# A change to a kernel

A Trainium2 kernel in raw Bass for eight cores. Each change is traced through the code before it is run; then its result is given, and at the end why.

## The inputs

From the reference program:

~~~python
D_MODEL = 1024
BATCH = 8
SEQ = 4096
DEPTH = 2
MIX_WIDTH = D_MODEL
DIFF_HEADS = 4
DIFF_QK_DIM = 64
DIFF_V_DIM = 2 * DIFF_QK_DIM
DIFF_ROT_DIM = DIFF_QK_DIM // 4
ROPE_THETA = 500000.0
MLA_HEADS = 4
MLA_Q_RANK = 256
MLA_KV_RANK = 128
MLA_NOPE_DIM = 128
MLA_ROPE_DIM = 64
MLA_QK_DIM = MLA_NOPE_DIM + MLA_ROPE_DIM
MLA_V_DIM = 128
MLA_ROPE_THETA = 10000.0
DIFF_QK_COLS = DIFF_HEADS * 2 * DIFF_QK_DIM
DIFF_V_COLS = DIFF_HEADS * DIFF_V_DIM
IN_SPLITS = [
    DIFF_QK_COLS,
    2 * DIFF_QK_COLS,
    2 * DIFF_QK_COLS + DIFF_V_COLS,
    2 * DIFF_QK_COLS + DIFF_V_COLS + MLA_Q_RANK,
    2 * DIFF_QK_COLS + DIFF_V_COLS + MLA_Q_RANK + MLA_KV_RANK,
]
IN_COLS = IN_SPLITS[-1] + MLA_ROPE_DIM
OUT_COLS = DIFF_HEADS * DIFF_V_DIM + MLA_HEADS * MLA_V_DIM
D_FF = 2816
N_EXPERTS = 8
TOP_K = 2
D_FF_EXPERT = D_FF // TOP_K
N_DENSE_LAYERS = (DEPTH + 1) // 2
N_MOE_LAYERS = DEPTH // 2
Q_BLOCK = 128
NORM_EPS = 1e-6
def setup_inputs(seed: int = 0) -> dict:
    key = jax.random.key(seed)
    ks = jax.random.split(key, 24)
    f32 = jnp.float32
    def nrm(k, shape, scale):
        return jax.random.normal(k, shape, f32) * scale
    def gain(k, shape):
        return 1.0 + 0.02 * jax.random.normal(k, shape, f32)
    return {
        "x": nrm(ks[0], (BATCH, SEQ, D_MODEL), 1.0),
        "attn_norm_g": gain(ks[1], (DEPTH, D_MODEL)),
        "w_in": nrm(ks[2], (DEPTH, D_MODEL, IN_COLS), D_MODEL ** -0.5),
        "diff_q_norm_g": gain(ks[3], (DEPTH, DIFF_QK_DIM)),
        "diff_k_norm_g": gain(ks[4], (DEPTH, DIFF_QK_DIM)),
        "diff_lambda": nrm(ks[5], (DEPTH, 4, DIFF_QK_DIM), 0.1),
        "diff_subln_g": gain(ks[6], (DEPTH, DIFF_V_DIM)),
        "mla_q_ln_g": gain(ks[7], (DEPTH, MLA_Q_RANK)),
        "w_uq": nrm(ks[8], (DEPTH, MLA_Q_RANK, MLA_HEADS * MLA_QK_DIM), MLA_Q_RANK ** -0.5),
        "mla_kv_ln_g": gain(ks[9], (DEPTH, MLA_KV_RANK)),
        "w_ukv": nrm(ks[10], (DEPTH, MLA_KV_RANK, MLA_HEADS * (MLA_NOPE_DIM + MLA_V_DIM)), MLA_KV_RANK ** -0.5),
        "mla_qk_norm_g": gain(ks[11], (DEPTH, 2, MLA_QK_DIM)),
        "w_o": nrm(ks[12], (DEPTH, OUT_COLS, D_MODEL), OUT_COLS ** -0.5),
        "ffn_norm_g": gain(ks[13], (DEPTH, D_MODEL)),
        "dense_w_gate": nrm(ks[14], (N_DENSE_LAYERS, D_MODEL, D_FF), D_MODEL ** -0.5),
        "dense_w_up": nrm(ks[15], (N_DENSE_LAYERS, D_MODEL, D_FF), D_MODEL ** -0.5),
        "dense_w_down": nrm(ks[16], (N_DENSE_LAYERS, D_FF, D_MODEL), D_FF ** -0.5),
        "router_w": nrm(ks[17], (N_MOE_LAYERS, D_MODEL, N_EXPERTS), D_MODEL ** -0.5),
        "moe_w_gate": nrm(ks[18], (N_MOE_LAYERS, N_EXPERTS, D_MODEL, D_FF_EXPERT), D_MODEL ** -0.5),
        "moe_w_up": nrm(ks[19], (N_MOE_LAYERS, N_EXPERTS, D_MODEL, D_FF_EXPERT), D_MODEL ** -0.5),
        "moe_w_down": nrm(ks[20], (N_MOE_LAYERS, N_EXPERTS, D_FF_EXPERT, D_MODEL), D_FF_EXPERT ** -0.5),
    }
~~~

## The kernel

This version passes the check below. Parts that the changes do not touch are left out, as marked.

~~~python
# ... lines 1 to 3 stand in the diff
import ml_dtypes
import concourse.bass as bass
import concourse.mybir as mybir
# ... lines 7 to 12 stand in the diff
S = 4096
D = 1024
NT = S // 128
DEPTH = 2
EPS = 1e-6
# ... lines 18 to 23 stand in the diff
    def __init__(self, h):
        self.h = h
        self.v = 0
class Slot:
    __slots__ = ("wr", "rd")
    def __init__(self):
        self.wr = []
        self.rd = []
class KB:
    def __init__(self, depth=DEPTH, stop_after=None, debug=False):
        self.depth = depth
        self.stop_after = stop_after
        self.debug = debug
        nc = self.nc = bass.Bass("TRN2", target_bir_lowering=False)
        self.E = dict(pe=nc.tensor, dve=nc.vector, act=nc.scalar, pool=nc.gpsimd, sp=nc.sync)
        self.csem = {k: nc.alloc_semaphore("c_" + k) for k in ("pe", "dve", "act", "pool")}
        self.ccnt = dict.fromkeys(self.csem, 0)
# ... lines 41 to 47 stand in the diff
        self.uid = 0
        self.const_s = None
        self.log = [] if debug else None
    def sig(self, e, ins):
        self.ccnt[e] += 1
        ins.then_inc(self.csem[e], 1)
        if self.log is not None:
            self.log.append(("inc", e, self.csem[e].num, 1))
        return (self.csem[e], self.ccnt[e])
    def wait(self, e, toks):
        for tok in toks:
            sem, v = tok
            key = (e, sem.num)
            if self.waited.get(key, 0) >= v:
                continue
            self.waited[key] = v
            self.E[e].wait_ge(sem, v)
            if self.log is not None:
                self.log.append(("wait", e, sem.num, v))
    def _deps(self, e, reads, writes):
        toks = []
        for s in reads:
            toks.extend(s.wr)
        for s in writes:
            toks.extend(s.rd)
            toks.extend(s.wr)
        self.wait(e, toks)
    def _commit(self, tok, reads, writes):
        for s in reads:
            if s is not self.const_s:
                s.rd.append(tok)
        for s in writes:
            s.wr = [tok]
            s.rd = []
    def op(self, e, fn, reads=(), writes=()):
        self._deps(e, reads, writes)
        ins = fn(self.E[e])
        tok = self.sig(e, ins)
        self._commit(tok, reads, writes)
        return tok
    def dsem(self):
        d = self.dsems[self.dptr]
        self.dptr += 1
        return d
    def dma(self, q, out, in_, ds, reads=(), writes=(), **kw):
        self._deps(q, reads, writes)
        ins = self.E[q].dma_start(out=out, in_=in_, **kw)
        ins.then_inc(ds.h, 16)
        ds.v += 16
        if self.log is not None:
            self.log.append(("dma", q, ds.h.num, 16))
# ... lines 99 to 104 stand in the diff
        ins = None
        for (o, l, r, st, sp) in mms:
            ins = self.nc.tensor.matmul(o, lhsT=l, rhs=r, start=st, stop=sp)
        tok = self.sig("pe", ins)
        self._commit(tok, reads, [bs])
        return tok
    def tr_group(self, bank_i, trs, ident, reads=()):
        bs = self.bank_s[bank_i]
        self._deps("pe", reads, [bs])
        ins = None
        for (o, i) in trs:
            ins = self.nc.tensor.transpose(out=o, in_=i, identity=ident)
        tok = self.sig("pe", ins)
        self._commit(tok, reads, [bs])
        return tok
    def barrier(self):
        toks = [(self.csem[c], self.ccnt[c]) for c in self.csem if self.ccnt[c] > 0]
        toks += [(d.h, d.v) for d in self.dsems + self.swsems if d.v > 0]
        for e in self.E:
            self.wait(e, toks)
    def begin_phase(self):
# ... lines 126 to 131 stand in the diff
    def end_phase(self):
        self.barrier()
        self.stack.close()
        self.stack = None
    def sb(self, name, shape, dt):
        self.uid += 1
        return self.stack.enter_context(self.nc.sbuf_tensor("%s_%d" % (name, self.uid), shape, dt))
# ... lines 139 to 149 left out
    def bank_bf(self, i):
        return self.banks[i][:].bitcast(BF16)
    def build(self):
# ... lines 153 to 173 left out
        self.mwg = din("moe_w_gate", [8, D, FFE])
        self.mwu = din("moe_w_up", [8, D, FFE])
        self.mwd = din("moe_w_down", [8, FFE, D])
# ... lines 177 to 180 left out
        xr = self.xr = self.y
        kind = "ExternalOutput" if self.debug else "Internal"
        def dscr(name, shape, dt):
            return nc.dram_tensor(name, shape, dt, kind=kind).ap()
# ... lines 185 to 189 left out
        self.b_win = dscr("b_win", [DEPTH, D, INC], BF16)
        self.b_wuq = dscr("b_wuq", [DEPTH, 256, 768], BF16)
        self.b_wukv = dscr("b_wukv", [DEPTH, 128, 1024], BF16)
        self.b_wo = dscr("b_wo", [DEPTH, D, D], BF16)
# ... lines 194 to 202 stand in the diff
        self.ones_b = A("ones_b", [128, 128], BF16)
        self.sc_attn = A("sc_attn", [128, DEPTH, 8], F32)
        self.sc_ffn = A("sc_ffn", [128, DEPTH, 8], F32)
        self.sc_qln = A("sc_qln", [128, DEPTH, 2], F32)
# ... lines 207 to 210 left out
        self.gm = A("gm", [128, DEPTH, 2, 192], F32)
        self.lamt = A("lamt", [128, DEPTH, 256], F32)
        self.lamw = A("lamw", [128, 8], F32)
        self.neglam = A("neglam", [128, DEPTH], F32)
# ... lines 215 to 221 stand in the diff
        self.setup_wjobs()
        self.dkeep = self.dptr
        if self.log is not None:
            snap = {self.csem[c].num: self.ccnt[c] for c in self.csem}
            snap.update({d.h.num: d.v for d in self.dsems + self.swsems + [self.xinit]})
            self.log.append(("snapshot", snap))
        for l in range(self.depth):
            self.phase1(l)
            if self.stop_after == "p1_%d" % l:
                return self.finish()
            self.phase2(l)
            if self.stop_after == "p2_%d" % l:
                return self.finish()
# ... lines 235 to 241 stand in the diff
    def finish(self):
        self.barrier()
        return self.nc
    def setup_consts(self):
        nc = self.nc
        cs = self.const_s
        ds = self.dsem()
        toks = []
        def ld(out, in_, **kw):
            ins = nc.sync.dma_start(out=out, in_=in_, **kw)
            ins.then_inc(ds.h, 16)
            ds.v += 16
        self.xinit = self.dsem()
# ... lines 255 to 266 left out
        nc.vector.wait_ge(ds.h, ds.v)
        nc.gpsimd.wait_ge(ds.h, ds.v)
        nc.scalar.wait_ge(ds.h, ds.v)
        V = nc.vector
        sv = self.csem["dve"]
        def vop(ins):
            self.ccnt["dve"] += 1
            ins.then_inc(sv, 1)
            V.wait_ge(sv, self.ccnt["dve"])
        def aop(ins):
            self.ccnt["act"] += 1
            ins.then_inc(self.csem["act"], 1)
            nc.scalar.wait_ge(self.csem["act"], self.ccnt["act"])
            V.wait_ge(self.csem["act"], self.ccnt["act"])
        vop(V.tensor_copy(out=self.ident_b[:], in_=self.ident_f[:]))
# ... lines 282 to 290 left out
        for l in range(DEPTH):
# ... lines 292 to 296 left out
            nc.scalar.wait_ge(sv, self.ccnt["dve"])
# ... lines 298 to 307 left out
            vop(V.tensor_scalar(out=self.negM[:, l, 0:1], in0=self.gmax[:, 4:5], scalar1=float(-math.sqrt(64.0)),
                                scalar2=None, op0=ALU.mult))
            vop(V.tensor_scalar(out=self.negM[:, l, 1:2], in0=self.gmax[:, 5:6], scalar1=float(-math.sqrt(192.0)),
                                scalar2=None, op0=ALU.mult))
# ... lines 312 to 324 stand in the diff
        self.w_bd = [self.dsem() for _ in range(NB)]
        self.w_nb = NB
        self.wjobs = []
        self.wnext = 0
# ... lines 329 to 332 left out
        def add(src, dst, R, C, sc):
            ncs = 1 if C <= CM else 2
            cw = C // ncs
            for c in range(R // 128):
                for j in range(ncs):
# ... lines 338 to 343 stand in the diff
            add(self.w_ukv[l], self.b_wukv[l], 128, 1024, lambda c, l=l: self.sc_kvln[:, l, c:c + 1])
            self.wtags["attn%d" % l] = len(self.wjobs)
            add(self.w_o[l], self.b_wo[l], D, D, lambda c, l=l: self.sc_wo[:, l, c:c + 1])
            self.wtags["wo%d" % l] = len(self.wjobs)
        attn(0)
        add(self.dwg, self.b_dwg, D, 2816, lambda c: self.sc_ffn[:, 0, c:c + 1])
        add(self.dwu, self.b_dwu, D, 2816, lambda c: self.sc_ffn[:, 0, c:c + 1])
        add(self.dwd, self.b_dwd, 2816, D, one)
        self.wtags["ffn0"] = len(self.wjobs)
# ... lines 353 to 361 stand in the diff
        for ent in self.wcastq:
            (i, dst, C, call) = ent
            if call > upto:
# ... lines 365 to 390 left out
        for _ in range(n):
# ... lines 392 to 399 left out
    def pump_until(self, tag, engs=("dve", "act")):
        tgt = self.wtags[tag]
        while self.wnext < tgt:
            self.pump(1, engs)
        self.wcall += 1
        self._wstage_store(self.wcall)
        self._wstage_cast(self.wcall, engs)
        self._wstage_store(self.wcall)
        self.wait("sp", [(d.h, d.v) for d in self.w_bd if d.v > 0])
    def gpump(self, rounds, engs=("dve", "act")):
        for _ in range(rounds):
# ... lines 411 to 419 left out
        sq, sq_s, ssg, ssg_s, lg, lg_s, rsg, rsg_s, tmp, tmp_s, xr_, xr_s, ac, ac_s, sw, sw_s = W_
# ... lines 421 to 458 left out
        tok = self.op("pool", lambda p: p.tensor_tensor(out=dst_rot, in0=ac3, in1=sw3, op=ALU.add),
                      reads=[ac_s, sw_s], writes=[dst_slot])
        yield
        return tok
    def phase1(self, l):
# ... lines 464 to 467 left out
        sb = self.sb
# ... lines 469 to 472 left out
        d0 = self.dsem()
# ... lines 474 to 476 left out
        w_s.wr = [tokw]
        def bufs(name, shape, dt, n):
            return [sb(name, shape, dt) for _ in range(n)], [Slot() for _ in range(n)]
        xt, xt_s = bufs("xt", [128, D], F32, 2)
        hb, hb_s = bufs("hb", [128, D], BF16, 2)
        hT, hT_s = bufs("hT", [128, D], BF16, 2)
# ... lines 483 to 504 left out
        xt_d = [self.dsem() for _ in range(2)]
        cs_d_ = [self.dsem() for _ in range(4)]
        cs_m_ = [self.dsem() for _ in range(4)]
        vb_d = [self.dsem() for _ in range(3)]
        vmb_d = [self.dsem() for _ in range(3)]
        st_d = [self.dsem() for _ in range(2)]
# ... lines 511 to 523 left out
        self.wait("pool", gdf_s.wr)
# ... lines 525 to 528 left out
        MMB = [2, 3, 4, 5, 6, 7]
        self.mmi = 0
        self.tpi = 0
# ... lines 532 to 667 left out
        def stCt(t):
# ... lines 669 to 676 left out
            if tl == 0:
                old = stage_s[sg].rd + stage_s[sg].wr
                self.wait("act", old)
                self.wait("dve", old)
# ... lines 681 to 711 left out
    def phase2(self, l):
        self.begin_phase()
        nc = self.nc
        sb = self.sb
# ... lines 716 to 721 left out
        ld_d = [self.dsem() for _ in range(2)]
# ... lines 723 to 729 left out
        tb = [sb("tb", [128, 512], F32) for _ in range(2)]
# ... lines 731 to 734 left out
        rs2_s = [Slot() for _ in range(2)]
        ocs = [sb("ocs", [128, 512], BF16) for _ in range(2)]
        ocs_s = [Slot() for _ in range(2)]
        ocs_d = [self.dsem() for _ in range(2)]
# ... lines 739 to 741 left out
        self.op("pool", lambda p: p.affine_select(out=mk[:], in_=mk[:], pattern=[[1, 128]], compare_op=ALU.is_ge,
                                                  fill=-30000.0, base=0, channel_multiplier=-1), writes=[mk_s])
# ... lines 744 to 749 left out
        qkt = self.qkt
        heads = [("d", h) for h in range(4)] + [("m", h) for h in range(4)]
        self.gi = 0
        self.oci = 0
# ... lines 754 to 759 stand in the diff
        def run_due(force=False, tag=None):
            while True:
                due = [d for d in deferred if (force or d[0] <= self.gstep) and (tag is None or d[2] == tag)]
                if not due:
# ... lines 764 to 771 left out
            self._deps("sp", [], [s])
# ... lines 773 to 794 left out
        for hi, (typ, h) in enumerate(heads):
# ... lines 796 to 817 left out
            def qk(si):
                Qb, m, j = steps[si]
                r = max(0, j - 4 * Qb)
                N = (4 - r) * 128
# ... lines 822 to 889 left out
            for si in range(n):
                Qb, m, j = steps[si]
                self.gstep += 1
# ... lines 893 to 898 stand in the diff
                N = (4 - r) * 128
                c0 = r * 128
                bi = SB_[si % 3]
# ... lines 902 to 913 left out
                last = (j == 4 * Qb + 3)
                nc.tensor.matmul(self.banks[ot][:, c0:512], lhsT=vs[i][:, j, :], rhs=pt[pi_][:, 0:N], start=(j == 0), stop=last,
                                 skip_group_check=True)
                ins = nc.tensor.matmul(self.banks[sm][:, c0:512], lhsT=self.ones_b[:], rhs=pt[pi_][:, 0:N], start=(j == 0),
                                       stop=last, skip_group_check=True)
                tok = self.sig("pe", ins)
# ... lines 920 to 929 left out
    def phase3a(self, l):
# ... lines 931 to 933 left out
        sb = self.sb
        moe = (l % 2 == 1)
# ... lines 936 to 938 left out
        d0 = self.dsem()
        w_s.wr = [self.dma("sp", wo[:], self.b_wo[l].rearrange("(c p) n -> p c n", p=128), d0)]
        def bufs(name, shape, dt, n):
            return [sb(name, shape, dt) for _ in range(n)], [Slot() for _ in range(n)]
        oc, oc_s = bufs("oc", [128, 8, 512], BF16, 2)
        xt, xt_s = bufs("xt", [128, D], F32, 2)
        x1 = [sb("x1", [128, D], F32) for _ in range(3)]
# ... lines 946 to 969 stand in the diff
        st_d = [self.dsem() for _ in range(2)]
        TPB = [0, 1]
        MMB = [2, 3]
        FTB = [4, 5]
        LGB = [6, 7]
        self.tpi = 0
        self.mmi = 0
        self.lgi = 0
        def stA(t):
            b = t % 2
            b3 = t % 3
# ... lines 981 to 988 left out
            for hf in range(2):
                mb = MMB[self.mmi % 2]
# ... lines 991 to 999 left out
        def stB(t):
            b = t % 2
            b3 = t % 3
# ... lines 1003 to 1007 left out
            yield
            self.op("act", lambda a: a.activation(out=self.junk[:], in_=x1[b3][:], func=AF.Square, accum_out=sm[:, 0:1]),
                    reads=x1_s[b3], writes=[ss2_s[b]])
# ... lines 1011 to 1019 stand in the diff
            self.tr_group(bi, [(bv[:, k * 128:(k + 1) * 128], h2[b][:, k * 128:(k + 1) * 128]) for k in range(8)],
                          self.ident_b[:], reads=[h2_s[b]])
            yield
            stg = stage[sg]
            if tl == 0:
                self.wait("act", stage_s[sg].rd + stage_s[sg].wr)
                stage_s[sg].wr = []
                stage_s[sg].rd = []
            tok = self.op("act", lambda a: a.copy(out=stg[:, :, tl * 128:(tl + 1) * 128],
# ... lines 1029 to 1036 left out
        def stR(t):
            b = t % 2
            b3 = t % 3
# ... lines 1040 to 1051 left out
                yield
            lb = LGB[self.lgi % 2]
            self.lgi += 1
            mms = [(self.banks[lb][:, 0:8], h2fT[b][:, k * 128:(k + 1) * 128], self.rw_s[:, k, :], k == 0, k == 7)
# ... lines 1056 to 1088 stand in the diff
                gens.append(stA(i))
            if 0 <= i - 1 < NT:
                gens.append(stB(i - 1))
            if moe and 0 <= i - 2 < NT:
                gens.append(stR(i - 2))
# ... lines 1094 to 1100 stand in the diff
        nc = self.nc
        sb = self.sb
        moe = (l % 2 == 1)
        NE = 8 if moe else 2
        wg = [sb("wg", [128, 8, FFE], BF16) for _ in range(2)]
        wu = [sb("wu", [128, 8, FFE], BF16) for _ in range(2)]
        wd = sb("wd", [128, NCH, D], BF16)
        wgu_s = [Slot() for _ in range(2)]
        wd_s = Slot()
        wgu_d = [self.dsem() for _ in range(2)]
        wd_d = self.dsem()
        hTb = [sb("hTb", [128, 8, 512], BF16) for _ in range(2)]
        hTb_s = [Slot() for _ in range(2)]
        hTb_d = [self.dsem() for _ in range(2)]
        aT = [sb("aT", [128, NCH, 512], BF16) for _ in range(2)]
        aT_s = [Slot() for _ in range(2)]
        NSG = 3
        sgb = [sb("sgb", [128, 512], F32) for _ in range(NSG)]
        sgb_s = [Slot() for _ in range(NSG)]
        NOS = 2
        ost = [sb("ost", [128, D], F32) for _ in range(NOS)]
        ost_s = [Slot() for _ in range(NOS)]
        ost_d = self.swsems[:NOS]
        xrow_s = [Slot() for _ in range(NT)]
        GB = [0, 1]
        UB = [2, 3]
        DB = [4, 5]
        self.gi = 0
        self.di = 0
        self.oi = 0
        self.si = 0
        self.evi = 0
        def load_gu(e):
            i = e % 2
            self._deps("sp", [], [wgu_s[i]])
            if moe:
                gsrc = self.b_mwg[e].rearrange("(c p) n -> p c n", p=128)
                usrc = self.b_mwu[e].rearrange("(c p) n -> p c n", p=128)
            else:
                gsrc = self.b_dwg[:, e * FFE:(e + 1) * FFE].rearrange("(c p) n -> p c n", p=128)
                usrc = self.b_dwu[:, e * FFE:(e + 1) * FFE].rearrange("(c p) n -> p c n", p=128)
            self.dma("sp", wg[i][:], gsrc, wgu_d[i])
            tok = self.dma("sp", wu[i][:], usrc, wgu_d[i])
            wgu_s[i].wr = [tok]
            wgu_s[i].rd = []
        def load_d(e):
            if moe:
                dsrc = self.b_mwd[e].rearrange("(c p) n -> p c n", p=128)
            else:
                dsrc = self.b_dwd[e * FFE:(e + 1) * FFE, :].rearrange("(c p) n -> p c n", p=128)
            self.dma("sp", wd[:], dsrc, wd_d, writes=[wd_s])
# ... lines 1152 to 1156 left out
        def gate_up(e, blk, bi_):
            i = e % 2
            hi = bi_ % 2
            ai = bi_ % 2
            for c in range(NCH):
                gb = GB[self.gi % 2]
                ub = UB[self.gi % 2]
                self.gi += 1
                mms = [(self.banks[gb][:, :], wg[i][:, k, c * 128:(c + 1) * 128], hTb[hi][:, k, :], k == 0, k == 7) for k in range(8)]
                self.mm_group(gb, mms, reads=[wgu_s[i], hTb_s[hi]])
                mms = [(self.banks[ub][:, :], wu[i][:, k, c * 128:(c + 1) * 128], hTb[hi][:, k, :], k == 0, k == 7) for k in range(8)]
                self.mm_group(ub, mms, reads=[wgu_s[i], hTb_s[hi]])
                si_ = self.si % NSG
                self.si += 1
                self.op("act", lambda a: a.activation(out=sgb[si_][:], in_=self.banks[gb][:, :], func=AF.Silu),
                        reads=[self.bank_s[gb]], writes=[sgb_s[si_]])
                tok = self.op("dve", lambda v: v.tensor_tensor(out=aT[ai][:, c, :], in0=sgb[si_][:], in1=self.banks[ub][:, :],
                                                               op=ALU.mult),
                              reads=[sgb_s[si_], self.bank_s[ub]], writes=[aT_s[ai]] if c == 0 else [])
                if c > 0:
                    aT_s[ai].wr.append(tok)
        def down(e, blk, bi_):
            ai = bi_ % 2
            for tq in range(4):
# ... lines 1181 to 1184 left out
                self.wait("act", rdt)
                self.wait("dve", rdt)
                ost_s[oi_].rd = []
                ost_s[oi_].wr = []
                for hf in range(2):
# ... lines 1190 to 1207 left out
                    else:
# ... lines 1209 to 1211 left out
                        else:
                            tok = self.op("dve", lambda v: v.tensor_copy(out=dst, in_=self.banks[db][:, :]),
# ... lines 1214 to 1222 left out
        for bi_, (e, blk) in enumerate(seq):
# ... lines 1224 to 1229 left out
            if bi_ + 1 < len(seq):
                gate_up(seq[bi_ + 1][0], seq[bi_ + 1][1], bi_ + 1)
            if e != cur_wd:
                load_d(e)
# ... lines 1234 to 1239 stand in the diff
    ang = (np.arange(S, dtype=np.float32)[:, None] * inv_freq[None, :]).astype(np.float32)
    c = np.cos(ang.astype(np.float64)).astype(np.float32)
    s = np.sin(ang.astype(np.float64)).astype(np.float32)
    return np.ascontiguousarray(np.concatenate([c, c, -s, s], axis=1))
# ... lines 1244 to 1291 left out
~~~

## The check

Each version is built for the chip and then run in the instruction-level simulator with its race detector on. The run must end, and the outputs must be finite and agree with the reference within bounds. A version can fail by a data race, a semaphore race, a deadlock, NaN or inf, wrong values, a read of memory that it has not written, or a refusal by the build. The simulator fills memory that was never written with NaN and refuses most reads of bytes that still belong to an earlier tile. The race detector takes semaphore waits and drains, with what follows from them, as order. Queue order serves between TensorE's matmuls and transposes, except in the row-tile case below; on another engine it does not order a compute instruction's write after an earlier compute instruction's read, whatever the distance. It also counts as data races, when nothing orders them, two engines on one PSUM bank and 32-partition quadrant, reads included; two matmuls from different row tiles of one tiling mode into one bank and quadrant; and two Pool instructions in which different Q7 cores both read or both write the same 16 partitions, the cores being counted from each operand's start partition. A wait on an engine's compute instruction covers its earlier compute instructions. Most reads of SBUF or PSUM bytes last written under another tensor's name are refused, padding included.

## Change 1, to the kernel above

~~~diff
--- before.py
+++ after.py
@@ -1,3 +1,4 @@
+import dataclasses
 import math
 from contextlib import ExitStack
 import numpy as np
@@ -7,6 +8,8 @@
 from concourse.bass_utils import run_bass_kernel_spmd
 F32 = mybir.dt.float32
 BF16 = mybir.dt.bfloat16
+I32 = mybir.dt.int32
+U32 = mybir.dt.uint32
 ALU = mybir.AluOpType
 AF = mybir.ActivationFunctionType
 AX = mybir.AxisListType
@@ -18,6 +21,10 @@
 INC = 1984
 FFE = 1408
 NCH = FFE // 128
+BT = 512
+NBLK = 2 * S // BT + 7
+EP = S + BT
+XROWS = 8 * EP + BT
 ROPE_THETA = 500000.0
 MLA_ROPE_THETA = 10000.0
 class DSem:
@@ -41,7 +48,9 @@
         self.waited = {}
         self.dsems = [DSem(nc.alloc_semaphore("d%d" % i)) for i in range(72)]
         self.dptr = 0
-        self.swsems = [DSem(nc.alloc_semaphore("sw%d" % i)) for i in range(3)]
+        self.swsems = [DSem(nc.alloc_semaphore("sw%d" % i)) for i in range(16)]
+        self.swptr = 0
+        self.bregs = {}
         self.banks = [nc.alloc_psum_tensor("bank%d" % i, [128, 512], F32) for i in range(8)]
         self.bank_s = [Slot() for _ in range(8)]
         self.stack = None
@@ -99,6 +108,24 @@
         tok = (ds.h, ds.v)
         self._commit(tok, reads, writes)
         return tok
+    def swsem(self):
+        d = self.swsems[self.swptr]
+        self.swptr += 1
+        return d
+    def idma(self, out, out_idx, in_, in_idx, ds, bound, reads=(), writes=()):
+        self._deps("pool", reads, writes)
+        if bound not in self.bregs:
+            self.bregs[bound] = self.nc.gpsimd.to_reg(bound)
+        bound = self.bregs[bound]
+        oo = bass.IndirectOffsetOnAxis(ap=out_idx, axis=0) if out_idx is not None else None
+        io = bass.IndirectOffsetOnAxis(ap=in_idx, axis=0) if in_idx is not None else None
+        ins = self.nc.gpsimd.indirect_dma_start(out=out, out_offset=oo, in_=in_, in_offset=io, bounds_check=bound,
+                                                oob_is_err=False)
+        ins.then_inc(ds.h, 16)
+        ds.v += 16
+        tok = (ds.h, ds.v)
+        self._commit(tok, reads, writes)
+        return tok
     def mm_group(self, bank_i, mms, reads=()):
         bs = self.bank_s[bank_i]
         self._deps("pe", reads, [bs])
@@ -126,6 +153,7 @@
         self.barrier()
         self.stack = ExitStack()
         self.dptr = self.dkeep
+        self.swptr = 0
         for b in self.bank_s:
             b.wr = []
             b.rd = []
@@ -194,9 +222,11 @@
         self.b_dwg = dscr("b_dwg", [D, 2816], BF16)
         self.b_dwu = dscr("b_dwu", [D, 2816], BF16)
         self.b_dwd = dscr("b_dwd", [2816, D], BF16)
-        self.b_mwg = dscr("b_mwg", [8, D, FFE], BF16)
-        self.b_mwu = dscr("b_mwu", [8, D, FFE], BF16)
-        self.b_mwd = dscr("b_mwd", [8, FFE, D], BF16)
+        self.b_mwg = dscr("b_mwg", [8 * 128, 8 * FFE], BF16)
+        self.b_mwu = dscr("b_mwu", [8 * 128, 8 * FFE], BF16)
+        self.b_mwd = dscr("b_mwd", [8 * 128, NCH * D], BF16)
+        self.xg = dscr("xg", [XROWS, D], BF16)
+        self.meta = dscr("meta", [XROWS, 2], I32)
         A = nc.alloc_sbuf_tensor
         self.ident_f = A("ident_f", [128, 128], F32)
         self.ident_b = A("ident_b", [128, 128], BF16)
@@ -215,7 +245,14 @@
         self.negM = A("negM", [128, DEPTH, 2], F32)
         self.gmax = A("gmax", [128, 8], F32)
         self.rw_s = A("rw_s", [128, 8, 8], F32)
-        self.comb = A("comb", [128, NT, 8], F32)
+        self.utri = A("utri", [128, 128], BF16)
+        self.tokid = A("tokid", [128, NT], I32)
+        self.iot8 = A("iot8", [128, 2, 8], F32)
+        self.ebase = A("ebase", [128, 8], F32)
+        self.j512 = A("j512", [128, 8, 8], F32)
+        self.biot = A("biot", [128, NBLK], F32)
+        self.zrow = A("zrow", [128, D], BF16)
+        self.btab = A("btab", [128, 4, NBLK], I32)
         self.junk = A("junk", [128, 1024], BF16)
         self.const_s = Slot()
         self.setup_consts()
@@ -235,7 +272,10 @@
             self.phase3a(l)
             if self.stop_after == "p3a_%d" % l:
                 return self.finish()
-            self.phase3b(l)
+            if l % 2 == 1:
+                self.phase3moe(l)
+            else:
+                self.phase3b(l)
             if self.stop_after == "p3b_%d" % l:
                 return self.finish()
         return self.finish()
@@ -312,13 +352,45 @@
         for c in range(8):
             vop(V.tensor_scalar(out=self.rw_s[:, c, :], in0=self.rw_s[:, c, :], scalar1=self.sc_ffn[:, 1, c:c + 1],
                                 scalar2=None, op0=ALU.mult))
-        vop(V.memset(self.comb[:], 1.0))
+        G = nc.gpsimd
+        def gop(ins):
+            self.ccnt["pool"] += 1
+            ins.then_inc(self.csem["pool"], 1)
+            G.wait_ge(self.csem["pool"], self.ccnt["pool"])
+            V.wait_ge(self.csem["pool"], self.ccnt["pool"])
+        with ExitStack() as st:
+            ti = st.enter_context(nc.sbuf_tensor("c_ti", [128, 128], I32))
+            mt = st.enter_context(nc.sbuf_tensor("c_mt", [128, XROWS // 128, 2], I32))
+            vop(V.memset(self.utri[:], 1.0))
+            vop(V.memset(self.zrow[:], 0.0))
+            vop(V.memset(mt[:], 0))
+            G.wait_ge(sv, self.ccnt["dve"])
+            gop(G.affine_select(out=self.utri[:], in_=self.utri[:], pattern=[[1, 128]], compare_op=ALU.is_gt, fill=0.0,
+                                base=0, channel_multiplier=-1))
+            gop(G.iota(self.tokid[:], pattern=[[128, NT]], base=0, channel_multiplier=1))
+            def fiota(dst, n, pattern):
+                gop(G.iota(ti[:, 0:n], pattern=pattern, base=0, channel_multiplier=0))
+                vop(V.tensor_copy(out=dst, in_=ti[:, 0:n]))
+                G.wait_ge(sv, self.ccnt["dve"])
+            fiota(self.iot8[:].rearrange("p a b -> p (a b)"), 16, [[0, 2], [1, 8]])
+            fiota(self.ebase[:], 8, [[EP, 8]])
+            fiota(self.j512[:].rearrange("p a b -> p (a b)"), 64, [[0, 8], [BT, 8]])
+            fiota(self.biot[:], NBLK, [[1, NBLK]])
+            vop(V.memset(mt[:, :, 0:1], 1 << 20))
+            md = self.dsem()
+            nc.sync.wait_ge(sv, self.ccnt["dve"])
+            ins = nc.sync.dma_start(out=self.meta.rearrange("(p a) c -> p a c", p=128), in_=mt[:])
+            ins.then_inc(md.h, 16)
+            md.v += 16
+            for e_ in (nc.vector, nc.gpsimd, nc.scalar, nc.tensor, nc.sync):
+                e_.wait_ge(md.h, md.v)
     def setup_wjobs(self):
         nc = self.nc
         NB = 3
         CM = 1408
-        self.w_fst = [nc.alloc_sbuf_tensor("wf%d" % i, [128, CM], F32) for i in range(NB)]
-        self.w_bst = [nc.alloc_sbuf_tensor("wb%d" % i, [128, CM], BF16) for i in range(NB)]
+        self.wstack = ExitStack()
+        self.w_fst = [self.wstack.enter_context(nc.sbuf_tensor("wf%d" % i, [128, CM], F32)) for i in range(NB)]
+        self.w_bst = [self.wstack.enter_context(nc.sbuf_tensor("wb%d" % i, [128, CM], BF16)) for i in range(NB)]
         self.w_fs = [Slot() for _ in range(NB)]
         self.w_bs = [Slot() for _ in range(NB)]
         self.w_fd = [self.dsem() for _ in range(NB)]
@@ -338,6 +410,9 @@
                     self.wjobs.append((src[c * 128:(c + 1) * 128, j * cw:(j + 1) * cw],
                                        dst[c * 128:(c + 1) * 128, j * cw:(j + 1) * cw], cw, sc(c)))
         one = lambda c: self.ones[:, 0:1]
+        def addp(src, dst, e, R, C, sc):
+            for c in range(R // 128):
+                self.wjobs.append((src[c * 128:(c + 1) * 128, :], dst[e * 128:(e + 1) * 128, c * C:(c + 1) * C], C, sc(c)))
         def attn(l):
             add(self.w_in[l], self.b_win[l], D, INC, lambda c, l=l: self.sc_attn[:, l, c:c + 1])
             add(self.w_uq[l], self.b_wuq[l], 256, 768, lambda c, l=l: self.sc_qln[:, l, c:c + 1])
@@ -353,9 +428,9 @@
         if self.depth > 1:
             attn(1)
             for e in range(8):
-                add(self.mwg[e], self.b_mwg[e], D, FFE, lambda c: self.sc_ffn[:, 1, c:c + 1])
-                add(self.mwu[e], self.b_mwu[e], D, FFE, lambda c: self.sc_ffn[:, 1, c:c + 1])
-                add(self.mwd[e], self.b_mwd[e], FFE, D, one)
+                addp(self.mwg[e], self.b_mwg, e, D, FFE, lambda c: self.sc_ffn[:, 1, c:c + 1])
+                addp(self.mwu[e], self.b_mwu, e, D, FFE, lambda c: self.sc_ffn[:, 1, c:c + 1])
+                addp(self.mwd[e], self.b_mwd, e, FFE, D, one)
             self.wtags["ffn1"] = len(self.wjobs)
     def _wstage_store(self, upto):
         keep = []
@@ -754,6 +829,8 @@
         self.rci = 0
         self.tbi = 0
         self.gstep = 0
+        self.zi = 0
+        zd = self.dsem()
         deferred = []
         def defer(delay, fn, tag):
             deferred.append((self.gstep + delay, fn, tag))
@@ -893,6 +970,11 @@
                 run_due()
                 if si % 6 == 0:
                     self.pump(1, engs=("dve",))
+                if l == self.depth - 1 and si % 8 == 4 and self.zi < XROWS // BT:
+                    z0 = self.zi * BT
+                    self.zi += 1
+                    self.dma("sp", self.xg[z0:z0 + BT, :].rearrange("(p a) n -> p a n", p=128),
+                             self.zrow[:].unsqueeze(1).broadcast_to([128, BT // 128, D]), zd)
                 if si + 2 < n:
                     qk(si + 2)
                 r = max(0, j - 4 * Qb)
@@ -946,24 +1028,32 @@
         x1_s = [[Slot(), Slot()] for _ in range(3)]
         smB = [sb("smB", [128, 4], F32) for _ in range(2)]
         ss2_s, lg2_s, rs2_s = [Slot(), Slot()], [Slot(), Slot()], [Slot(), Slot()]
-        h2, h2_s = bufs("h2", [128, D], BF16, 2)
+        h2, h2_s = bufs("h2", [128, D], BF16, 4 if moe else 2)
+        NH2 = len(h2)
         stage = [sb("stage", [128, 8, 512], BF16) for _ in range(2)]
         stage_s = [Slot(), Slot()]
         if moe:
             h2f, h2f_s = bufs("h2f", [128, D], F32, 2)
             h2fT = [sb("h2fT", [128, D], F32) for _ in range(2)]
             h2fT_s = [[Slot(), Slot()] for _ in range(2)]
-            lgall = sb("lgall", [128, NT, 8], F32)
-            lgall_s = Slot()
-            rd = sb("rd", [128, NT, 8], F32)
-            rd_s = Slot()
-            rt1 = sb("rt1", [128, NT, 8], F32)
-            rt1_s = Slot()
-            rt2 = sb("rt2", [128, NT, 8], F32)
-            rt2_s = Slot()
-            rm = sb("rm", [128, 4, NT], F32)
-            rm_s = [Slot() for _ in range(4)]
-            comb_s = Slot()
+            NR = 3
+            lgt, lgt_s = bufs("lgt", [128, 8], F32, NR)
+            m8, m8_s = bufs("m8", [128, 8], F32, NR)
+            ix, ix_s = bufs("ix", [128, 8], U32, NR)
+            ixf, ixf_s = bufs("ixf", [128, 2], F32, NR)
+            oh, oh_s = bufs("oh", [128, 2, 8], F32, NR)
+            sel, sel_s = bufs("sel", [128, 8], BF16, NR)
+            pos, pos_s = bufs("pos", [128, 8], F32, NR)
+            ohp, ohp_s = bufs("ohp", [128, 2, 8], F32, NR)
+            slf, slf_s = bufs("slf", [128, 2], F32, NR)
+            slot, slot_s = bufs("slot", [128, 2], U32, NR)
+            gt, gt_s = bufs("gt", [128, 4], F32, NR)
+            mtb, mtb_s = bufs("mtb", [128, 4], I32, NR)
+            selacc = sb("selacc", [128, 8], BF16)
+            selacc_s = Slot()
+            self.op("dve", lambda v: v.memset(selacc[:], 0.0), writes=[selacc_s])
+            xg_d = [self.swsem() for _ in range(4)]
+            mt_d = [self.swsem() for _ in range(NR)]
         oc_d = [self.dsem() for _ in range(2)]
         xt_d = [self.dsem() for _ in range(2)]
         x1_d = [self.dsem() for _ in range(3)]
@@ -1011,9 +1101,12 @@
             yield
             self.rstd(sm[:, 0:1], ss2_s[b], sm[:, 2:3], rs2_s[b], sm[:, 1:2], lg2_s[b], 1.0 / D)
             yield
+            b = t % NH2
             self.op("dve", lambda v: v.tensor_scalar(out=h2[b][:], in0=x1[b3][:], scalar1=sm[:, 2:3], scalar2=None,
-                                                     op0=ALU.mult), reads=x1_s[b3] + [rs2_s[b]], writes=[h2_s[b]])
-            yield
+                                                     op0=ALU.mult), reads=x1_s[b3] + [rs2_s[t % 2]], writes=[h2_s[b]])
+            yield
+            if moe:
+                return
             bi = TPB[self.tpi % 2]
             self.tpi += 1
             bv = self.bank_bf(bi)
@@ -1056,33 +1149,85 @@
                    for k in range(8)]
             self.mm_group(lb, mms, reads=h2fT_s[b])
             yield
-            tok = self.op("dve", lambda v: v.tensor_copy(out=lgall[:, t, :], in_=self.banks[lb][:, 0:8]),
-                          reads=[self.bank_s[lb]], writes=[])
-            lgall_s.wr.append(tok)
-            yield
+            r = t % NR
+            hb_ = t % NH2
+            dv = lambda fn, rd_, wr_: self.op("dve", fn, reads=rd_, writes=wr_)
+            dv(lambda v: v.tensor_copy(out=lgt[r][:], in_=self.banks[lb][:, 0:8]), [self.bank_s[lb]], [lgt_s[r]])
+            dv(lambda v: v.max(out=m8[r][:], in_=lgt[r][:]), [lgt_s[r]], [m8_s[r]])
+            dv(lambda v: v.max_index(out=ix[r][:], in_max=m8[r][:], in_values=lgt[r][:]), [lgt_s[r], m8_s[r]], [ix_s[r]])
+            yield
+            dv(lambda v: v.tensor_copy(out=ixf[r][:], in_=ix[r][:, 0:2]), [ix_s[r]], [ixf_s[r]])
+            dv(lambda v: v.tensor_tensor(out=gt[r][:, 0:1], in0=m8[r][:, 1:2], in1=m8[r][:, 0:1], op=ALU.subtract),
+               [m8_s[r]], [gt_s[r]])
+            self.op("act", lambda a: a.activation(out=gt[r][:, 1:2], in_=gt[r][:, 0:1], func=AF.Exp), reads=[],
+                    writes=[gt_s[r]])
+            dv(lambda v: v.tensor_tensor(out=oh[r][:], in0=self.iot8[:], in1=ixf[r][:].unsqueeze(2).broadcast_to([128, 2, 8]),
+                                         op=ALU.is_equal), [ixf_s[r]], [oh_s[r]])
+            dv(lambda v: v.tensor_tensor(out=sel[r][:], in0=oh[r][:, 0, :], in1=oh[r][:, 1, :], op=ALU.add),
+               [oh_s[r]], [sel_s[r]])
+            rb = LGB[self.lgi % 2]
+            self.lgi += 1
+            self.mm_group(rb, [(self.banks[rb][:, 0:8], self.utri[:], sel[r][:], True, False),
+                               (self.banks[rb][:, 0:8], self.ones_b[:], selacc[:], False, True)],
+                          reads=[sel_s[r], selacc_s])
+            yield
+            dv(lambda v: v.tensor_scalar(out=gt[r][:, 2:3], in0=gt[r][:, 1:2], scalar1=1.0, scalar2=None, op0=ALU.add),
+               [], [gt_s[r]])
+            dv(lambda v: v.reciprocal(out=gt[r][:, 3:4], in_=gt[r][:, 2:3]), [], [gt_s[r]])
+            dv(lambda v: v.tensor_copy(out=mtb[r][:, 1:2].bitcast(F32), in_=gt[r][:, 3:4]), [gt_s[r]], [mtb_s[r]])
+            dv(lambda v: v.tensor_tensor(out=mtb[r][:, 3:4].bitcast(F32), in0=gt[r][:, 3:4], in1=gt[r][:, 1:2], op=ALU.mult),
+               [gt_s[r]], [mtb_s[r]])
+            dv(lambda v: v.tensor_copy(out=mtb[r][:].rearrange("p (a b) -> p a b", b=2)[:, :, 0], in_=self.tokid[:, t:t + 1].broadcast_to([128, 2])), [], [mtb_s[r]])
+            yield
+            dv(lambda v: v.tensor_tensor(out=pos[r][:], in0=self.banks[rb][:, 0:8], in1=self.ebase[:], op=ALU.add),
+               [self.bank_s[rb]], [pos_s[r]])
+            dv(lambda v: v.tensor_tensor(out=selacc[:], in0=selacc[:], in1=sel[r][:], op=ALU.add), [sel_s[r]], [selacc_s])
+            dv(lambda v: v.tensor_tensor(out=ohp[r][:], in0=oh[r][:], in1=pos[r][:].unsqueeze(1).broadcast_to([128, 2, 8]),
+                                         op=ALU.mult), [oh_s[r], pos_s[r]], [ohp_s[r]])
+            dv(lambda v: v.tensor_reduce(out=slf[r][:], in_=ohp[r][:], axis=AX.X, op=ALU.add), [ohp_s[r]], [slf_s[r]])
+            dv(lambda v: v.tensor_copy(out=slot[r][:], in_=slf[r][:]), [slf_s[r]], [slot_s[r]])
+            yield
+            for k in range(2):
+                self.idma(self.xg[:, :], slot[r][:, k:k + 1], h2[hb_][:], None, xg_d[hb_], XROWS - 1,
+                          reads=[h2_s[hb_], slot_s[r]])
+                self.idma(self.meta[:, :], slot[r][:, k:k + 1], mtb[r][:, 2 * k:2 * k + 2], None, mt_d[r], XROWS - 1,
+                          reads=[mtb_s[r], slot_s[r]])
+                yield
         def router_finish():
-            def bc(ap2):
-                return ap2.unsqueeze(2).broadcast_to([128, NT, 8])
-            self.op("dve", lambda v: v.tensor_reduce(out=rm[:, 0, :], in_=lgall[:], axis=AX.X, op=ALU.max),
-                    reads=[lgall_s], writes=[rm_s[0]])
-            self.op("dve", lambda v: v.tensor_tensor(out=rd[:], in0=lgall[:], in1=bc(rm[:, 0, :]), op=ALU.subtract),
-                    reads=[lgall_s, rm_s[0]], writes=[rd_s])
-            self.op("dve", lambda v: v.tensor_scalar(out=rt1[:], in0=rd[:], scalar1=0.0, scalar2=-1e30, op0=ALU.is_ge,
-                                                     op1=ALU.mult), reads=[rd_s], writes=[rt1_s])
-            self.op("dve", lambda v: v.tensor_tensor(out=rt1[:], in0=rt1[:], in1=rd[:], op=ALU.add),
-                    reads=[rd_s], writes=[rt1_s])
-            self.op("dve", lambda v: v.tensor_reduce(out=rm[:, 1, :], in_=rt1[:], axis=AX.X, op=ALU.max),
-                    reads=[rt1_s], writes=[rm_s[1]])
-            self.op("dve", lambda v: v.tensor_tensor(out=rt1[:], in0=rd[:], in1=bc(rm[:, 1, :]), op=ALU.is_ge),
-                    reads=[rd_s, rm_s[1]], writes=[rt1_s])
-            self.op("act", lambda a: a.activation(out=rt2[:], in_=rd[:], func=AF.Exp), reads=[rd_s], writes=[rt2_s])
-            self.op("dve", lambda v: v.tensor_tensor(out=rt1[:], in0=rt1[:], in1=rt2[:], op=ALU.mult),
-                    reads=[rt2_s], writes=[rt1_s])
-            self.op("dve", lambda v: v.tensor_reduce(out=rm[:, 2, :], in_=rt1[:], axis=AX.X, op=ALU.add),
-                    reads=[rt1_s], writes=[rm_s[2]])
-            self.op("dve", lambda v: v.reciprocal(out=rm[:, 3, :], in_=rm[:, 2, :]), reads=[rm_s[2]], writes=[rm_s[3]])
-            self.op("dve", lambda v: v.tensor_tensor(out=self.comb[:], in0=rt1[:], in1=bc(rm[:, 3, :]), op=ALU.mult),
-                    reads=[rt1_s, rm_s[3]], writes=[comb_s])
+            z = Slot()
+            cnt = sb("cnt", [128, 8], F32)
+            cmp = sb("cmp", [128, 8, 8], F32)
+            nb = sb("nb", [128, 8], F32)
+            one8 = sb("one8", [128, 8], F32)
+            cum = sb("cum", [128, 8], F32)
+            ge = sb("ge", [128, NBLK, 8], F32)
+            gn = sb("gn", [128, NBLK, 8], F32)
+            eb = sb("eb", [128, NBLK], F32)
+            st_ = sb("st_", [128, NBLK], F32)
+            row = sb("row", [128, NBLK], F32)
+            dv = lambda fn, rd_=(): self.op("dve", fn, reads=list(rd_), writes=[z])
+            rb = LGB[self.lgi % 2]
+            self.mm_group(rb, [(self.banks[rb][:, 0:8], self.ones_b[:], selacc[:], True, True)], reads=[selacc_s])
+            dv(lambda v: v.tensor_copy(out=cnt[:], in_=self.banks[rb][:, 0:8]), [self.bank_s[rb]])
+            dv(lambda v: v.memset(one8[:], 1.0))
+            dv(lambda v: v.tensor_tensor(out=cmp[:], in0=cnt[:].unsqueeze(2).broadcast_to([128, 8, 8]), in1=self.j512[:],
+                                         op=ALU.is_gt))
+            dv(lambda v: v.tensor_reduce(out=nb[:], in_=cmp[:], axis=AX.X, op=ALU.add))
+            dv(lambda v: v.tensor_tensor_scan(out=cum[:], data0=one8[:], data1=nb[:], initial=0.0, op0=ALU.mult, op1=ALU.add))
+            dv(lambda v: v.tensor_tensor(out=ge[:], in0=self.biot[:].unsqueeze(2).broadcast_to([128, NBLK, 8]),
+                                         in1=cum[:].unsqueeze(1).broadcast_to([128, NBLK, 8]), op=ALU.is_ge))
+            dv(lambda v: v.tensor_reduce(out=eb[:], in_=ge[:], axis=AX.X, op=ALU.add))
+            dv(lambda v: v.tensor_tensor(out=gn[:], in0=ge[:], in1=nb[:].unsqueeze(1).broadcast_to([128, NBLK, 8]), op=ALU.mult))
+            dv(lambda v: v.tensor_reduce(out=st_[:], in_=gn[:], axis=AX.X, op=ALU.add))
+            dv(lambda v: v.tensor_tensor(out=row[:], in0=self.biot[:], in1=st_[:], op=ALU.subtract))
+            dv(lambda v: v.tensor_scalar(out=row[:], in0=row[:], scalar1=float(BT), scalar2=None, op0=ALU.mult))
+            dv(lambda v: v.tensor_scalar(out=st_[:], in0=eb[:], scalar1=float(EP), scalar2=None, op0=ALU.mult))
+            dv(lambda v: v.tensor_tensor(out=row[:], in0=row[:], in1=st_[:], op=ALU.add))
+            dv(lambda v: v.tensor_scalar(out=row[:], in0=row[:], scalar1=float(8 * EP), scalar2=None, op0=ALU.min))
+            dv(lambda v: v.tensor_scalar(out=eb[:], in0=eb[:], scalar1=7.0, scalar2=None, op0=ALU.min))
+            for i, (src, mul) in enumerate(((eb, 128 * 8 * FFE), (eb, 128 * NCH * D), (row, D), (row, 2))):
+                dv(lambda v: v.tensor_scalar(out=st_[:], in0=src[:], scalar1=float(mul), scalar2=None, op0=ALU.mult))
+                dv(lambda v: v.tensor_copy(out=self.btab[:, i, :], in_=st_[:]))
         for i in range(NT + 2):
             gens = []
             if i < NT:
@@ -1094,7 +1239,10 @@
             self.interleave(gens)
         if moe:
             router_finish()
+            self.pump_until("ffn%d" % l)
         self.end_phase()
+        if moe:
+            self.wstack.close()
     def phase3b(self, l):
         self.begin_phase()
         self.pump_until("ffn%d" % l)
@@ -1234,6 +1382,140 @@
                 cur_wd = e
             down(e, blk, bi_)
         self.end_phase()
+    def phase3moe(self, l):
+        self.begin_phase()
+        nc = self.nc
+        sb = self.sb
+        wg = [sb("wg", [128, 8, FFE], BF16) for _ in range(2)]
+        wu = [sb("wu", [128, 8, FFE], BF16) for _ in range(2)]
+        wd = sb("wd", [128, NCH, D], BF16)
+        wgu_s = [Slot() for _ in range(2)]
+        wd_s = Slot()
+        wgu_d = [self.dsem() for _ in range(2)]
+        wd_d = self.dsem()
+        xb = [sb("xb", [128, 4, D], BF16) for _ in range(2)]
+        xb_s = [Slot() for _ in range(2)]
+        xb_d = [self.dsem() for _ in range(2)]
+        mb = [sb("mb", [128, 4, 2], I32) for _ in range(3)]
+        mb_s = [Slot() for _ in range(3)]
+        mb_d = [self.dsem() for _ in range(3)]
+        hT = [sb("hT", [128, 8, 512], BF16) for _ in range(2)]
+        hT_s = [Slot() for _ in range(2)]
+        aT = [sb("aT", [128, NCH, 512], BF16) for _ in range(2)]
+        aT_s = [Slot() for _ in range(2)]
+        NSG = 3
+        sgb = [sb("sgb", [128, 512], F32) for _ in range(NSG)]
+        sgb_s = [Slot() for _ in range(NSG)]
+        NOS = 5
+        ost = [sb("ost", [128, D], F32) for _ in range(NOS)]
+        ost_s = [Slot() for _ in range(NOS)]
+        og_d = [self.swsem() for _ in range(NOS)]
+        os_d = [self.swsem() for _ in range(NOS)]
+        for o in range(NOS):
+            self.op("pool", lambda p: p.memset(ost[o][:], 0.0), writes=[ost_s[o]])
+        GB, UB, DB, TB = [0, 1], [2, 3], [4, 5], [6, 7]
+        self.gi = self.di = self.si = self.tpi = 0
+        scat = []
+        def dyn_dma(out, src, i, b, last, ds, **kw):
+            self.uid += 1
+            r = nc.sync.alloc_register("o%d" % self.uid)
+            nc.sync.reg_load(r, self.btab[0:1, i, b:b + 1])
+            v = nc.sync.snap(r, donate=True, min_val=0, max_val=last)
+            tok = self.dma("sp", out, dataclasses.replace(src, offset=v), ds, **kw)
+            nc.sync.free_register(nc.sync.lower_val(v * (2 if src.dtype == BF16 else 4)))
+            nc.sync.free_register(v.val)
+            return tok
+        def load_x(b):
+            dyn_dma(mb[b % 3][:], self.meta[0:BT, :].rearrange("(a p) c -> p a c", p=128), 3, b, 8 * EP * 2, mb_d[b % 3],
+                    writes=[mb_s[b % 3]])
+            dyn_dma(xb[b % 2][:], self.xg[0:BT, :].rearrange("(a p) n -> p a n", p=128), 2, b, 8 * EP * D, xb_d[b % 2],
+                    writes=[xb_s[b % 2]])
+        def load_gu(b):
+            i = b % 2
+            self._deps("sp", [], [wgu_s[i]])
+            dyn_dma(wg[i][:].rearrange("p c n -> p (c n)"), self.b_mwg[0:128, :], 0, b, 7 * 128 * 8 * FFE, wgu_d[i])
+            tok = dyn_dma(wu[i][:].rearrange("p c n -> p (c n)"), self.b_mwu[0:128, :], 0, b, 7 * 128 * 8 * FFE, wgu_d[i])
+            wgu_s[i].wr = [tok]
+            wgu_s[i].rd = []
+        def load_d(b):
+            dyn_dma(wd[:].rearrange("p c n -> p (c n)"), self.b_mwd[0:128, :], 1, b, 7 * 128 * NCH * D, wd_d, writes=[wd_s])
+        def tr_block(b):
+            i = b % 2
+            toks = []
+            old = hT_s[i].rd + hT_s[i].wr
+            self.wait("act", old)
+            hT_s[i].rd = []
+            for tq in range(4):
+                tb = TB[self.tpi % 2]
+                self.tpi += 1
+                bv = self.bank_bf(tb)
+                self.tr_group(tb, [(bv[:, k * 128:(k + 1) * 128], xb[i][:, tq, k * 128:(k + 1) * 128]) for k in range(8)],
+                              self.ident_b[:], reads=[xb_s[i]])
+                toks.append(self.op("act", lambda a: a.copy(out=hT[i][:, :, tq * 128:(tq + 1) * 128],
+                                                            in_=bv[:, :].rearrange("p (k n) -> p k n", n=128)),
+                                    reads=[self.bank_s[tb]], writes=[]))
+            hT_s[i].wr = toks
+        def gate_up(b):
+            i = b % 2
+            for c in range(NCH):
+                gb = GB[self.gi % 2]
+                ub = UB[self.gi % 2]
+                self.gi += 1
+                for w, bk in ((wg, gb), (wu, ub)):
+                    self.mm_group(bk, [(self.banks[bk][:, :], w[i][:, k, c * 128:(c + 1) * 128], hT[i][:, k, :], k == 0, k == 7)
+                                       for k in range(8)], reads=[wgu_s[i], hT_s[i]])
+                si_ = self.si % NSG
+                self.si += 1
+                self.op("act", lambda a: a.activation(out=sgb[si_][:], in_=self.banks[gb][:, :], func=AF.Silu),
+                        reads=[self.bank_s[gb]], writes=[sgb_s[si_]])
+                tok = self.op("dve", lambda v: v.tensor_tensor(out=aT[i][:, c, :], in0=sgb[si_][:], in1=self.banks[ub][:, :],
+                                                               op=ALU.mult),
+                              reads=[sgb_s[si_], self.bank_s[ub]], writes=[aT_s[i]] if c == 0 else [])
+                if c > 0:
+                    aT_s[i].wr.append(tok)
+        def gather(b, tq):
+            o = (b * 4 + tq) % NOS
+            if tq == 0:
+                self.wait("pool", scat)
+            m = b % 3
+            self.idma(ost[o][:], None, self.xr[:, :], mb[m][:, tq, 0:1].bitcast(U32), og_d[o], S - 1,
+                      reads=[mb_s[m]], writes=[ost_s[o]])
+        def down(b):
+            i = b % 2
+            m = b % 3
+            for tq in range(4):
+                o = (b * 4 + tq) % NOS
+                for hf in range(2):
+                    db = DB[self.di % 2]
+                    self.di += 1
+                    self.mm_group(db, [(self.banks[db][:, :], aT[i][:, c, tq * 128:(tq + 1) * 128],
+                                        wd[:, c, hf * 512:(hf + 1) * 512], c == 0, c == NCH - 1) for c in range(NCH)],
+                                  reads=[aT_s[i], wd_s])
+                    dst = ost[o][:, hf * 512:(hf + 1) * 512]
+                    self.op("dve", lambda v: v.scalar_tensor_tensor(out=dst, in0=self.banks[db][:, :],
+                                                                    scalar=mb[m][:, tq, 1:2].bitcast(F32), in1=dst,
+                                                                    op0=ALU.mult, op1=ALU.add),
+                            reads=[self.bank_s[db], mb_s[m]], writes=[ost_s[o]])
+                scat.append(self.idma(self.xr[:, :], mb[m][:, tq, 0:1].bitcast(U32), ost[o][:], None, os_d[o], S - 1,
+                                      reads=[ost_s[o], mb_s[m]]))
+        load_x(0)
+        load_gu(0)
+        load_d(0)
+        tr_block(0)
+        for b in range(NBLK):
+            if b + 1 < NBLK:
+                load_x(b + 1)
+                load_gu(b + 1)
+            gate_up(b)
+            if b + 1 < NBLK:
+                tr_block(b + 1)
+            if b > 0:
+                down(b - 1)
+                load_d(b)
+            for tq in range(4):
+                gather(b, tq)
+        down(NBLK - 1)
+        self.end_phase()
 def _rope_table(theta, rot):
     half = rot // 2
     inv_freq = (1.0 / (np.float32(theta) ** (np.arange(half, dtype=np.float32) * np.float32(2.0 / rot)))).astype(np.float32)
~~~

### Trace

1. The diff, hunk by hunk.
- Constants: `BT=512`, `NBLK=16+7=23`, `EP=4608`, `XROWS=8*4608+512=37376`.
- `swsems` grows to 16; `swptr` resets per phase; `idma` issues indirect DMAs on Pool with a bound register.
- `b_mwg/u/d` become `[1024, ...]`, one row per partition; new DRAM `xg`, `meta`.
- `comb` is removed; new constants `utri`, `tokid`, `iot8`, `ebase`, `j512`, `biot`, `zrow`, `btab`.
- Layer 1 calls `phase3moe`.
- `setup_consts`: iotas through scoped `ti`, `meta` filled from scoped `mt` on semaphore `md`.
- `wf`/`wb` move to `wstack`; `addp` writes the new layout.
- `phase2`: zero fill of `xg` on `zd`.
- `phase3a`: four `h2`, per-tile router in `stR` (banks 6, 7), scatters on `xg_d`, `mt_d`; new `router_finish` fills `btab`.
- `phase3moe`: register-offset DMAs, banks 0 to 7, five `ost`, `og_d`, `os_d`.

2. Setup. `mt` is 292 × 2 × 4 = 2336 bytes. Each `vop` waits on itself; `gop` makes Pool and DVE wait. In `fiota`, `G.wait_ge(sv, ...)` orders the next iota after the copy out of `ti`. All five engines wait on `md` before the scope closes, so `wf`/`wb` can take those bytes. `affine_select` with value j − p > 0 keeps `utri[p, j] = 1` for p < j, which as `lhsT` counts earlier tokens. `meta` holds (2^20, 0) in every row.

3. Zero fill. It needs 37376 / 512 = 73 DMAs. A head has at least Σ(4Qb+4) = 144 steps for Qb 0..7; `si % 8 == 4` gives 18 per head, 144 over eight heads, so all 73 are issued. Nobody waits on `zd` until `barrier` takes its final value. Unused `xg` rows are finite zeros.

4. Layout. `addp` puts source rows c·128+p at row e·128+p, columns c·C onward, which is `p (c n)` in `wg`. An expert spans 128·8·1408 = 1,441,792 elements, the multiplier of `btab[:,0]`. The largest row offset is 36864·1024 = 37,748,736, above 2^24 but a multiple of 2^19, exact in fp32.

5. `selacc` in bf16. A partition adds at most 1 per tile, at most 32, exact. The matmul reads it through `selacc_s`, and the add writes it after `selacc_s.rd`. Positions reach at most 7·4608 + 4095 = 36351, exact and under the bound. `stR` runs to its end within one `interleave`, whose body is left out. Banks: `lb` and `rb` take 6 and 7, each guarded by `bank_s`. Readers there are DVE only.

6. `gt` reads with `reads=[]`. These are listed as `writes=[gt_s[r]]`, and `_deps` waits on both `rd` and `wr` of a written slot, so the subtract, Exp, add and reciprocal form a chain. The third `mtb` write waits on the second. The tile t+3 write of `mtb[r]` and `slot[r]` waits on the DMA tokens in `rd`.

7. Can a wait on `xg_d` or `mt_d` be met by the wrong DMA? For tile t the k=0 and k=1 scatters share `xg_d[t%4]`, values 16 and 32. The Trainium skill's "DMA: Bandwidth & Descriptors" states that with two DMAs in flight on one semaphore a wait for the first count can pass early on the second's increments. `slot_s[0].rd` after tile 0 holds (xg_d0,16), (mt_d0,16), (xg_d0,32), (mt_d0,32). `wait` emits one `wait_ge` per token not yet covered. At tile 3 the first `mtb[0]` write walks `mtb_s[0].rd` = [(mt_d0,16), (mt_d0,32)] and emits `wait_ge(mt_d0, 16)` on DVE, then `wait_ge(mt_d0, 32)`.

8. Is the first of these unambiguous? The k=1 scatter of tile 0 waits on `mtb_s.wr` and `slot_s.wr`, both DVE tokens; nothing makes Pool wait for `mt_d0 >= 16` before issuing it. Both DMAs are in flight together, each posting sixteen increments of 1, so the value 16 can be formed from either or a mix. The data stays safe, because the wait for 32 follows before the write. The wait for 16 is likely still one that different increments can meet, which is the definition of a semaphore race. Printed code elsewhere avoids the form: `load_gu` sets `wgu_s[i].wr = [tok]` with only the second DMA's token. The same pair appears at tile 3's `slot[0]` write (`xg_d0 >= 16`), and on every later tile.

9. Do the `xg` and `meta` scatters race on DRAM? Consecutive scatters name `self.xg[:, :]` with no slot for the tensor. The rows differ: position = expert base + count of earlier tokens, unique per token and expert. Real bytes do not overlap. Whether the detector follows resolved rows is something the Trainium skill does not say.

10. `router_finish`. All DVE operations chain through `z`. For counts near 1024, `nb` is 2 or 3; Σ nb ≤ 23. Block b ≥ Σ nb has `eb = 8`, row clamped to 36864, rows 36864..37375, inside `XROWS`, with token 2^20 and gate 0. `is_gt` against 0, 512, ..., 3584 gives ⌈cnt/512⌉. The barrier in `end_phase` orders `btab` before `reg_load`.

11. Space in `phase3moe`: `wg`+`wu` 4 × 22528 = 90112, `wd` 22528, `xb` 16384, `hT` 16384, `aT` 22528, `sgb` 6144, `ost` 20480, `mb` about 96: 194,656 bytes. The 25,344 bytes of `wf`/`wb` are freed first. Printed constants add about 3072 (`gm`), 2048 each for `lamt`, `junk`, `zrow`, and roughly 2.5 KiB of small tensors, near 206,400 of about 212,992. Some constants stand in lines left out, so the total cannot be closed.

12. `ost` ring. Block 0 gathers into 0..3, `down(0)` scatters them, block 1 gathers into 4, 0, 1, 2. Each gather waits on the earlier scatter through `ost_s.rd`. `og_d[o]` and `os_d[o]` carry one DMA at a time. `self.wait("pool", scat)` at `tq == 0` orders block b's gathers after block b−1's scatters; with five slots the four latest tokens lie on distinct semaphores. Within a block tokens are unique, so row updates do not collide. Padding rows skip the gather, add 0 × finite onto the memset or old values, and skip the scatter. `swsems` use: 7 in `phase3a`, 10 here, under 16.

13. `mb` ring of three: `load_x(b+1)` writes `mb[(b+1)%3]`, last read by block b−2, whose `down` ran in trip b−1; the write waits on those tokens. `load_d(b)` waits on `wd_s.rd` from `down(b-1)`. `tr_block(b+1)` waits on `gate_up(b-1)` through `hT_s.rd`. No wait points at a later instruction, so no cycle forms.

14. Weighing. The arithmetic and data ordering close. The intermediate waits of steps 7 and 8 occur on every schedule from tile 3 of layer 1's `phase3a`, before anything in `phase3moe` runs. A build refusal, from space or from `dyn_dma`'s register handling, would come earlier but is not shown by printed lines; a DRAM race report from step 9 is only possible. The forecast is a semaphore race on `mt_d[0]` at value 16.

Verdict before the run: it fails with a semaphore race (chance of passing: 30 in 100).

### Result

The version failed with a semaphore race.

~~~text
SemaphoreRace: DVE (I-60653) waits for semaphore $176 sw0 >= 528, which can be met by Pool (I-60393) (incremented it to 528) and also by Pool (I-60395) (incremented it to 544): on hardware the wait may pass after either.
~~~

## Trying a fix

Steps 7 and 8 found it. `sw0` is `xg_d[0]`; 528 and 544 are its `k=0` and `k=1` scatters, above 512 likely left by layer 0. The DVE wait comes from the retained first token. `wait` must take only each semaphore's largest count, which covers every such pair.

~~~diff
--- before.py
+++ after.py
@@ -65,6 +65,9 @@
         return (self.csem[e], self.ccnt[e])
     def wait(self, e, toks):
-        for tok in toks:
-            sem, v = tok
+        last = {}
+        for sem, v in toks:
+            if sem.num not in last or last[sem.num][1] < v:
+                last[sem.num] = (sem, v)
+        for sem, v in last.values():
             key = (e, sem.num)
             if self.waited.get(key, 0) >= v:
~~~

Each reuse now waits only for the count after both scatters. The next scatter on `xg_d` or `mt_d` follows a DVE write that waited for that count, so no other increment can meet it. The patch uses no SBUF and keeps every dependency. The remaining risk is hidden faults: the detector's view of unordered indirect scatters into `xg` and `meta`, or values in `phase3moe`. Chance of passing: 77 in 100.

The patched version passed the check.

The run confirms that no ambiguous wait is left on the simulated path; the patched version was not run on a chip. The patch only quiets the check, and only for pairs in one list: each dropped wait was followed on the same engine by the wait for the larger count, which stays. "must take" overstates it: one semaphore per `k` would need 14 of 16 `swsems`. "covers every such pair" is too wide: tokens in separate `wait` calls are not merged. The message bears out the 512; that layer 0 left it there rests on left-out lines.

## Why change 1 failed

The rule behind the message: a wait for at least a count races when it can be met by an increment that it does not count in place of one that it counts, because that increment is ordered neither after the wait nor after the increments that it counts. Here the second scatter's increment to 544 is ordered after neither. In the kernel before the change the same `wait` was safe at `load_gu`, which recorded only the last token of its pair.

By the code, only the checker objects: the wait for 544 follows on DVE before the write (not run on a chip).

The trace in hindsight. The forecast was right in kind but named another semaphore. Steps 7 and 8 decided it with the right mechanism, but overlooked `h2_s[0].rd`, through which `stB(4)` likely waits first.

- Step 7: `xg_d` "values 16 and 32" is false for `xg_d[0]`; they are 528 and 544, also in its list of `slot_s[0].rd`.
- Step 8: "`xg_d0 >= 16`" should be 528. If `stB(4)` waits first, `waited` already holds 544 for DVE, so the `slot[0]` write emits no `sw0` wait and "The same pair appears at tile 3's `slot[0]` write" is false as well.
- Step 14: "`mt_d[0]` at value 16" is not what was reported; the report is `sw0`, `xg_d[0]`, at 528. The patched version drops that `mt_d` wait.

The runs settle the doubts over space and `dyn_dma`, since the kernel built. The patched version keeps the scatters of step 9 and drew no DRAM race in the simulator. Steps 3, 5 and 11 rested on left-out lines, step 9 on unknown detector behaviour.

To carry over. When a change issues two DMAs on one semaphore and records both tokens on a slot, check every wait taken from that slot. A wait for the first count is safe if the second DMA is ordered after that wait or after the first DMA's completion; otherwise wait only for the final count, or give each DMA its own semaphore. Check each slot that the DMAs read or write, and carry the count over from earlier phases.
